# Deeper software pipelining of the TensorE norm sums, their use in the norms before the pool mixer, and a new pull schedule around the pool windows

A Trainium2 kernel in Tile, reviewed for correctness before it was run.

## The reference

~~~python
import math
import jax, jax.numpy as jnp
from jax import lax
import numpy as np
D_MODEL = 1024
BATCH = 1
SEQ = 128
DEPTH = 2
DEC_BATCH = 1
DEC_SEQ = 1024
PAST_LEN = 256
GRID_W = 64
N_EVEN = (DEPTH + 1) // 2
N_ODD = DEPTH // 2
DA_HEADS = 4
DA_QK = 64
DA_V = 2 * DA_QK
DA_WIDTH = DA_HEADS * DA_V
S5_WIDTH = D_MODEL - DA_WIDTH
S5_CH = 16
S5_GROUPS = S5_WIDTH // S5_CH
S5_STATE = 64
IN_WIDTH = 3 * DA_WIDTH + S5_WIDTH
POOL_WINDOWS = (2, 4, 8, 16)
POOL_GROUPS = len(POOL_WINDOWS)
POOL_CH = D_MODEL // POOL_GROUPS
FF_HIDDEN = 4 * D_MODEL
N_MOD = 6
ROPE_BASE = 10000.0
Q_BLOCK = 128
EPS = 1e-6
kernel_name = 'hybrid_diffattn_s5_pool_diffusion_step'
def rmsnorm(x, g):
    xf = x.astype(jnp.float32)
    y = xf * lax.rsqrt(jnp.mean(xf * xf, axis=-1, keepdims=True) + EPS)
    return y.astype(x.dtype) * g
def modulate(h, shift, scale):
    return h * (1 + scale) + shift
def axial_angles(L):
    rows = L // GRID_W
    row = jnp.repeat(jnp.arange(rows), GRID_W).astype(jnp.float32)
    col = jnp.tile(jnp.arange(GRID_W), rows).astype(jnp.float32)
    half = DA_QK // 2
    inv = 1.0 / (ROPE_BASE ** (jnp.arange(0, half, 2, dtype=jnp.float32) / half))
    return row[:, None] * inv, col[:, None] * inv
def rotate(seg, ang):
    cos = jnp.cos(ang)[None, :, None, None, :].astype(seg.dtype)
    sin = jnp.sin(ang)[None, :, None, None, :].astype(seg.dtype)
    x1, x2 = jnp.split(seg, 2, axis=-1)
    return jnp.concatenate([x1 * cos - x2 * sin, x2 * cos + x1 * sin], axis=-1)
def axial_rope(x):
    ang_r, ang_c = axial_angles(x.shape[1])
    half = DA_QK // 2
    return jnp.concatenate([rotate(x[..., :half], ang_r), rotate(x[..., half:], ang_c)], axis=-1)
def split_in(h, w_in):
    B, L, _ = h.shape
    z = h @ w_in
    q = z[..., :DA_WIDTH].reshape(B, L, DA_HEADS, 2, DA_QK)
    k = z[..., DA_WIDTH:2 * DA_WIDTH].reshape(B, L, DA_HEADS, 2, DA_QK)
    v = z[..., 2 * DA_WIDTH:3 * DA_WIDTH].reshape(B, L, DA_HEADS, DA_V)
    u = z[..., 3 * DA_WIDTH:]
    return q, k, v, u
def diff_lambda(lambda_qk, lam_init):
    lq1, lk1, lq2, lk2 = lambda_qk.astype(jnp.float32)
    return jnp.exp(jnp.sum(lq1 * lk1)) - jnp.exp(jnp.sum(lq2 * lk2)) + lam_init
def diff_attention(q, k, v, lam):
    B, Lq = q.shape[0], q.shape[1]
    nblk = Lq // Q_BLOCK
    scale = DA_QK ** -0.5
    qb = q.reshape(B, nblk, Q_BLOCK, DA_HEADS, 2, DA_QK).transpose(1, 0, 2, 3, 4, 5)
    def one_block(qblk):
        s = jnp.einsum('bqhmd,bkhmd->bhmqk', qblk, k).astype(jnp.float32) * scale
        p = jax.nn.softmax(s, axis=-1)
        w = p[:, :, 0] - lam * p[:, :, 1]
        return jnp.einsum('bhqk,bkhe->bqhe', w.astype(v.dtype), v)
    out = lax.map(one_block, qb)
    return out.transpose(1, 0, 2, 3, 4).reshape(B, Lq, DA_HEADS, DA_V)
def diff_head_out(o, subln_g, lam_init):
    B, L = o.shape[0], o.shape[1]
    o = rmsnorm(o, subln_g) * (1.0 - lam_init)
    return o.reshape(B, L, DA_WIDTH)
def s5_discretize(lam_re, lam_im, log_dt, b_re, b_im):
    lam_re = lam_re.astype(jnp.float32)
    lam_im = lam_im.astype(jnp.float32)
    dt = jnp.exp(log_dt.astype(jnp.float32))[:, None]
    mag = jnp.exp(lam_re * dt)
    ang = lam_im * dt
    a_re = mag * jnp.cos(ang)
    a_im = mag * jnp.sin(ang)
    den = lam_re * lam_re + lam_im * lam_im
    f_re = ((a_re - 1.0) * lam_re + a_im * lam_im) / den
    f_im = (a_im * lam_re - (a_re - 1.0) * lam_im) / den
    b_re = b_re.astype(jnp.float32)
    b_im = b_im.astype(jnp.float32)
    bb_re = f_re[..., None] * b_re - f_im[..., None] * b_im
    bb_im = f_re[..., None] * b_im + f_im[..., None] * b_re
    return a_re, a_im, bb_re, bb_im
def complex_affine_combine(e1, e2):
    a1r, a1i, b1r, b1i = e1
    a2r, a2i, b2r, b2i = e2
    return (a2r * a1r - a2i * a1i,
            a2r * a1i + a2i * a1r,
            a2r * b1r - a2i * b1i + b2r,
            a2r * b1i + a2i * b1r + b2i)
def s5_direction(uf, lam_re, lam_im, log_dt, b_re, b_im, c_re, c_im, h0, reverse):
    a_re, a_im, bb_re, bb_im = s5_discretize(lam_re, lam_im, log_dt, b_re, b_im)
    bu_re = jnp.einsum('blgh,gph->blgp', uf, bb_re)
    bu_im = jnp.einsum('blgh,gph->blgp', uf, bb_im)
    if h0 is not None:
        h0_re, h0_im = h0
        pos = -1 if reverse else 0
        bu_re = bu_re.at[:, pos].add(a_re * h0_re - a_im * h0_im)
        bu_im = bu_im.at[:, pos].add(a_re * h0_im + a_im * h0_re)
    elems = (jnp.broadcast_to(a_re, bu_re.shape), jnp.broadcast_to(a_im, bu_re.shape), bu_re, bu_im)
    _, _, h_re, h_im = lax.associative_scan(complex_affine_combine, elems, reverse=reverse, axis=1)
    y = (jnp.einsum('blgp,ghp->blgh', h_re, c_re.astype(jnp.float32))
         - jnp.einsum('blgp,ghp->blgh', h_im, c_im.astype(jnp.float32)))
    last = 0 if reverse else -1
    return y, h_re[:, last], h_im[:, last]
def s5_mixer(u, lam_re, lam_im, log_dt, b_re, b_im, c_re, c_im, d_skip, w_glu, h0):
    B, L, _ = u.shape
    uf = u.astype(jnp.float32).reshape(B, L, S5_GROUPS, S5_CH)
    ys, finals = [], []
    for dr in (0, 1):
        init = None if h0 is None else (h0[:, dr, :, :, 0].astype(jnp.float32), h0[:, dr, :, :, 1].astype(jnp.float32))
        y, fr, fi = s5_direction(uf, lam_re[dr], lam_im[dr], log_dt[dr], b_re[dr], b_im[dr],
                                 c_re[dr], c_im[dr], init, dr == 1)
        ys.append(y)
        finals.append(jnp.stack([fr, fi], axis=-1))
    y = (ys[0] + ys[1]).reshape(B, L, S5_WIDTH) + d_skip.astype(jnp.float32) * u.astype(jnp.float32)
    g = jax.nn.gelu(y).astype(u.dtype)
    out = g * jax.nn.sigmoid(g @ w_glu)
    state = jnp.stack(finals, axis=1).astype(u.dtype) if h0 is None else None
    return out, state
def pool_mixer(h, pool_w, pool_scale):
    B, L, D = h.shape
    hf = h.astype(jnp.float32)
    csum = jnp.concatenate([jnp.zeros((B, 1, D), jnp.float32), jnp.cumsum(hf, axis=1)], axis=1)
    t = jnp.arange(L)
    outs = []
    for g, w in enumerate(POOL_WINDOWS):
        lo = jnp.clip(t - w // 2, 0, L)
        hi = jnp.clip(t + w // 2, 0, L)
        seg = csum[..., g * POOL_CH:(g + 1) * POOL_CH]
        mean = (seg[:, hi] - seg[:, lo]) / (hi - lo).astype(jnp.float32)[None, :, None]
        outs.append(mean - hf[..., g * POOL_CH:(g + 1) * POOL_CH])
    z = jnp.stack(outs, axis=2).astype(h.dtype)
    z = jnp.einsum('blgc,gcd->blgd', z, pool_w).reshape(B, L, D)
    return z * pool_scale
def sq_relu_mlp(h, w1, w2):
    return jnp.square(jax.nn.relu(h @ w1)) @ w2
def setup_inputs(seed: int = 0) -> dict:
    key = jax.random.key(seed)
    ks = jax.random.split(key, 32)
    nrm = jax.random.normal
    f32 = jnp.float32
    lam_im_base = jnp.pi * jnp.arange(S5_STATE, dtype=f32)
    return {
        'x_prompt': nrm(ks[0], (BATCH, SEQ, D_MODEL), f32),
        'x_sample': nrm(ks[1], (DEC_BATCH, DEC_SEQ, D_MODEL), f32),
        'cache_k': nrm(ks[2], (DEC_BATCH, N_EVEN, PAST_LEN, DA_HEADS, 2 * DA_QK), f32),
        'cache_v': nrm(ks[3], (DEC_BATCH, N_EVEN, PAST_LEN, DA_HEADS, DA_V), f32),
        'state_s5': 0.5 * nrm(ks[4], (DEC_BATCH, N_EVEN, 2, S5_GROUPS, S5_STATE, 2), f32),
        'c': nrm(ks[5], (DEC_BATCH, D_MODEL), f32),
        'c_ctx': nrm(ks[6], (D_MODEL,), f32),
        'mod_w': 0.5 * D_MODEL ** -0.5 * nrm(ks[7], (DEPTH, D_MODEL, N_MOD * D_MODEL), f32),
        'mod_b': 0.01 * nrm(ks[8], (DEPTH, N_MOD * D_MODEL), f32),
        'norm_g': 1.0 + 0.02 * nrm(ks[9], (DEPTH, 2, D_MODEL), f32),
        'mix_w_in': D_MODEL ** -0.5 * nrm(ks[10], (N_EVEN, D_MODEL, IN_WIDTH), f32),
        'mix_w_out': D_MODEL ** -0.5 * nrm(ks[11], (N_EVEN, D_MODEL, D_MODEL), f32),
        'diff_lambda_qk': 0.1 * nrm(ks[12], (N_EVEN, 4, DA_QK), f32),
        'diff_subln_g': 1.0 + 0.02 * nrm(ks[13], (N_EVEN, DA_V), f32),
        's5_lambda_re': -0.5 + 0.01 * nrm(ks[14], (N_EVEN, 2, S5_GROUPS, S5_STATE), f32),
        's5_lambda_im': lam_im_base + 0.01 * nrm(ks[15], (N_EVEN, 2, S5_GROUPS, S5_STATE), f32),
        's5_log_dt': jax.random.uniform(ks[16], (N_EVEN, 2, S5_GROUPS), f32, math.log(1e-3), math.log(1e-1)),
        's5_b_re': (2 * S5_CH) ** -0.5 * nrm(ks[17], (N_EVEN, 2, S5_GROUPS, S5_STATE, S5_CH), f32),
        's5_b_im': (2 * S5_CH) ** -0.5 * nrm(ks[18], (N_EVEN, 2, S5_GROUPS, S5_STATE, S5_CH), f32),
        's5_c_re': (2 * S5_STATE) ** -0.5 * nrm(ks[19], (N_EVEN, 2, S5_GROUPS, S5_CH, S5_STATE), f32),
        's5_c_im': (2 * S5_STATE) ** -0.5 * nrm(ks[20], (N_EVEN, 2, S5_GROUPS, S5_CH, S5_STATE), f32),
        's5_d': nrm(ks[21], (N_EVEN, S5_WIDTH), f32),
        's5_w_glu': S5_WIDTH ** -0.5 * nrm(ks[22], (N_EVEN, S5_WIDTH, S5_WIDTH), f32),
        'pool_w': POOL_CH ** -0.5 * nrm(ks[23], (N_ODD, POOL_GROUPS, POOL_CH, POOL_CH), f32),
        'pool_scale': 1.0 + 0.02 * nrm(ks[24], (N_ODD, D_MODEL), f32),
        'ff_w1': D_MODEL ** -0.5 * nrm(ks[25], (DEPTH, D_MODEL, FF_HIDDEN), f32),
        'ff_w2': FF_HIDDEN ** -0.5 * nrm(ks[26], (DEPTH, FF_HIDDEN, D_MODEL), f32),
        'final_norm_g': 1.0 + 0.02 * nrm(ks[27], (D_MODEL,), f32),
    }
def reference(x_prompt, x_sample, cache_k, cache_v, state_s5, c, c_ctx, mod_w, mod_b, norm_g,
              mix_w_in, mix_w_out, diff_lambda_qk, diff_subln_g, s5_lambda_re, s5_lambda_im, s5_log_dt,
              s5_b_re, s5_b_im, s5_c_re, s5_c_im, s5_d, s5_w_glu, pool_w, pool_scale, ff_w1, ff_w2,
              final_norm_g):
    ctx = x_prompt
    lat = x_sample
    new_k, new_v, new_s = [], [], []
    for i in range(DEPTH):
        m_ctx = (jax.nn.silu(c_ctx) @ mod_w[i] + mod_b[i]).reshape(N_MOD, D_MODEL)
        m_lat = (jax.nn.silu(c) @ mod_w[i] + mod_b[i]).reshape(-1, N_MOD, 1, D_MODEL)
        hc = modulate(rmsnorm(ctx, norm_g[i, 0]), m_ctx[0], m_ctx[1])
        hl = modulate(rmsnorm(lat, norm_g[i, 0]), m_lat[:, 0], m_lat[:, 1])
        if i % 2 == 0:
            j = i // 2
            lam_init = 0.8 - 0.6 * math.exp(-0.3 * i)
            lam = diff_lambda(diff_lambda_qk[j], lam_init)
            s5p = (s5_lambda_re[j], s5_lambda_im[j], s5_log_dt[j], s5_b_re[j], s5_b_im[j],
                   s5_c_re[j], s5_c_im[j], s5_d[j], s5_w_glu[j])
            qc, kc, vc, uc = split_in(hc, mix_w_in[j])
            ac = diff_attention(qc, kc, vc, lam)
            sc, st_c = s5_mixer(uc, *s5p, None)
            oc = jnp.concatenate([diff_head_out(ac, diff_subln_g[j], lam_init), sc], axis=-1) @ mix_w_out[j]
            new_k.append(kc.reshape(kc.shape[0], kc.shape[1], DA_HEADS, 2 * DA_QK))
            new_v.append(vc)
            new_s.append(st_c)
            ql, kl, vl, ul = split_in(hl, mix_w_in[j])
            ql, kl = axial_rope(ql), axial_rope(kl)
            ck = cache_k[:, j].reshape(cache_k.shape[0], cache_k.shape[2], DA_HEADS, 2, DA_QK)
            k_all = jnp.concatenate([kl, ck], axis=1)
            v_all = jnp.concatenate([vl, cache_v[:, j]], axis=1)
            al = diff_attention(ql, k_all, v_all, lam)
            sl, _ = s5_mixer(ul, *s5p, state_s5[:, j])
            ol = jnp.concatenate([diff_head_out(al, diff_subln_g[j], lam_init), sl], axis=-1) @ mix_w_out[j]
        else:
            j = i // 2
            oc = pool_mixer(hc, pool_w[j], pool_scale[j])
            ol = pool_mixer(hl, pool_w[j], pool_scale[j])
        ctx = ctx + m_ctx[2] * oc
        lat = lat + m_lat[:, 2] * ol
        hc = modulate(rmsnorm(ctx, norm_g[i, 1]), m_ctx[3], m_ctx[4])
        hl = modulate(rmsnorm(lat, norm_g[i, 1]), m_lat[:, 3], m_lat[:, 4])
        ctx = ctx + m_ctx[5] * sq_relu_mlp(hc, ff_w1[i], ff_w2[i])
        lat = lat + m_lat[:, 5] * sq_relu_mlp(hl, ff_w1[i], ff_w2[i])
    y_prompt = rmsnorm(ctx, final_norm_g)
    y_sample = rmsnorm(lat, final_norm_g)
    new_cache_k = jnp.stack(new_k, axis=1)
    new_cache_v = jnp.stack(new_v, axis=1)
    new_state_s5 = jnp.stack(new_s, axis=1)
    return (y_prompt, y_sample, new_cache_k, new_cache_v, new_state_s5)
_drawn_inputs = setup_inputs
def setup_inputs(seed=0):
    import zlib
    import numpy as np
    out = dict(_drawn_inputs(seed))
    spreads = {}
    factors = {'cache_k': 3.481,
     'cache_v': 3.043,
     'norm_g': 2.937,
     'diff_lambda_qk': 5.08,
     'diff_subln_g': 21.899,
     's5_lambda_re': 63.629,
     's5_c_re': 24.424,
     's5_c_im': 24.096,
     'pool_scale': 75.742,
     'final_norm_g': 31.514,
     'state_s5': 8.0}
    for name, (base, spread) in spreads.items():
        noise = np.random.default_rng([zlib.crc32(name.encode()), seed]).standard_normal(out[name].shape)
        drawn = base * np.exp(spread * noise) if base else spread * noise
        out[name] = __import__('jax').numpy.asarray(drawn.astype(out[name].dtype))
    for name, factor in factors.items():
        out[name] = (out[name] * factor).astype(out[name].dtype)
    return out
~~~

## The kernel before

This version passed the check below.

Parts that the change does not touch are left out, as marked.

~~~python
import math
import numpy as np
import concourse.bass as bass
import concourse.tile as tile
from concourse import mybir
from concourse.masks import make_identity
F32 = mybir.dt.float32
F32R = mybir.dt.float32r
I32 = mybir.dt.int32
AF = mybir.ActivationFunctionType
ALU = mybir.AluOpType
AX = mybir.AxisListType
PSUM = bass.MemoryType.PSUM
DRAM = bass.MemoryType.DRAM
D = 1024
KT = 8
TL, TX = 1024, 128
NTOK = TL + TX
NB = 3
BN = 384
BX = BN + 2
HEADS = 4
PAST = 256
KEYS = TL + PAST
G = 32
C8 = 8
NCL, NCX = TL // C8, TX // C8
CX0 = NCL + 2
UC = CX0 + NCX
NPS = 3 * G + 256 + 2 * KT
SLOTS = UC + 1
BBN = 512 + 4 * UC
FF = 4096
NFF = FF // 128
EPS = 1e-6
RB = 3
CV = 5
SC = lambda n: (0, 0) if n < 4 else (2, 2)
PIN = "TPVSA"
PINA = "T"
L0 = (3,)
MI = 4
CMB = "A"
SO = 1
FP = ((), (), ())
TS = 4
T0 = 1
TABV = (0,)
SH1 = 3
YV = (0,)
GF = (True, True)
SQV = ()
SQP = ()
LS = 4
NS = 22
KH = (0, 3)
KN = {5: 0, 32: 3}
NP = 2
NQ = 0
MODT = (0, 1, 2, 3, 4, 5, 10, 11)
MODV = ((24, 40),)
TB = 3
MB = 2
LAM_INIT = 0.8 - 0.6 * math.exp(-0.3 * 0)
WINDOWS = (2, 4, 8, 16)
MAGIC = 12582912.0
SEGS = [[(0, BN, 0)], [(0, BN, 0)], [(0, 256, 0), (256, BN, 1)]]
def build(nc, tc, a, o, probe=None):
# ... lines 69 to 80 left out
    V, A, T, P, S_ = (Engine(n, e) for n, e in (("V", nc.vector), ("A", nc.scalar), ("T", nc.tensor),
# ... lines 82 to 87 left out
    class Pool:
        def __init__(self, name, side=None, space=None, waits="tile"):
# ... lines 90 to 96 left out
            self.cm = tc.tile_pool(**kw)
            self.p = self.cm.__enter__()
        def __call__(self, shape, dt, name, bufs=1, tag=None):
            return self.p.tile(shape, dt, name=name, tag=tag or name, bufs=bufs)
# ... lines 101 to 115 left out
    K = Pool("consts", side="left")
# ... lines 117 to 119 left out
    V.memset(ones32, 1.0)
    selbc = K([128, 128], F32, "selbc")
    V.memset(selbc, 0.0)
    for j in range(4):
        V.memset(selbc[32 * j:32 * j + 1, :], 1.0 / D)
    epsc = K([128, 1], F32, "epsc")
    V.memset(epsc, EPS)
# ... lines 127 to 144 left out
    W = Pool("W", side="left")
# ... lines 146 to 149 left out
    WA = [Pool("WA", side="left")]
    WB = [2]
    GB = [2]
    YB = [3]
    H = Pool("H", side="left")
    UR = Pool("u", side="left")
    ar8, ai8, ar16, ai16 = (UR([128, 2, G], F32, nm) for nm in ("ar8", "ai8", "ar16", "ai16"))
    def u_tile():
        return UR([128, C8, UC], F32, "U", bufs=4)
# ... lines 159 to 165 left out
    IT = Pool("inT", side="right")
    inT = IT([128, G, 2, 128], F32, "inT")
    S = Pool("s5p", side="right")
# ... lines 169 to 179 left out
    def mod_steps(layer, n, rawp=None, resp=None):
        gp = lambda shape, nm: psn(shape, F32, nm, bufs=GB[0], tag="g")
        pm = []
        raws = {}
# ... lines 184 to 216 left out
    last_ms = [None]
    def norm_sums(sq):
        ps = psn([128, BN], F32, "nps", bufs=GB[0], tag="g")
        for k in range(KT):
            g = k % 4
            T.matmul(ps[32 * g:32 * g + 32], ones32, sq[:, k], start=k < 4, stop=k >= 4, tile_position=(0, 32 * g))
        s4 = scratch()
        A.activation(s4, ps, AF.Copy)
        pb = psn([128, BN], F32, "npb", bufs=GB[0], tag="g")
        T.matmul(pb, selbc, s4, start=True, stop=True)
        return pb
    def norm_root(pb, y, u):
        A.activation(y, pb, AF.Ln, bias=epsc)
        A.activation(y, y, AF.Exp, scale=-0.5)
        tt(V, u, y, y, ALU.mult)
        stt(V, u, pb, epsc, u, ALU.add, ALU.mult)
        V.tensor_scalar(u, u, -0.5, 1.5, op0=ALU.mult, op1=ALU.add)
        tt(V, y, y, u, ALU.mult)
# ... lines 235 to 245 left out
    parts = lambda t: [t[:, k] for k in range(t.shape[1])]
    def weights(src, shape, scale=None, nm="w", nb=None, pool=None):
        return split(load_raw(src, shape), shape, scale, nm, nb, pool)
    def load_raw(src, shape):
        raw = raw_tile(shape)
        dma(raw, src)
        return raw
    def split(raw, shape, scale=None, nm="w", nb=None, pool=None):
        pool, nb = pool or WA[0], nb or WB[0]
        hi = pool(shape, F32R, nm + "h", bufs=nb)
        lo = pool(shape, F32R, nm + "l", bufs=nb)
        if scale is None:
            A.activation(hi, raw, AF.Copy)
# ... lines 259 to 285 left out
    def squares_x(b, ks):
        if b not in sqs:
            sqs[b] = H([128, KT, BX if b else BN], F32, f"sq{b}", tag=f"hi{min(b + 1, 2)}")[:, :, :BN]
        for k in ks:
            if (b, k) in SQV:
# ... lines 291 to 295 left out
    def sums(b):
        return norm_sums(sqs[b])
    def root(b, pb):
        ys.append(norm_root(pb, H([128, BN], F32, f"y{b}"), scratch()))
    def split_x(b):
        hi, lo = H([128, KT, BX if b == 2 else BN], F32R, f"hi{b}"), []
# ... lines 302 to 326 left out
    wr.append(load_raw(a["w_in"][1], [128, KT, 128]))
    wu.append(split(wr[0], [128, KT, 128]))
    with tc.issue_after(last_ms[0].ins):
        load_x(1, dma2)
    act = split_x(0)
    wu.append(split(wr[1], [128, KT, 128]))
    def expf(y, x, n):
        t = S([128, 36], F32, "ex_t")[:, :n]
# ... lines 335 to 482 left out
    U = [u_tile() for i in range(4)]
    when = iter(((0, 1), (2,), (3,), (4, 5), (6,), (7,)))
    for pair in range(2):
        us_ = []
        for i in range(2 * pair, 2 * pair + 2):
            if i >= 2:
                wu.append(weights(a["w_in"][i], [128, KT, 128]))
            usm = S([128, C8, UC], F32, "usm", bufs=2)
            V.memset(usm[:, :, NCL:CX0], 0.0)
# ... lines 492 to 512 left out
    R = Pool("mix", side="left")
    ST = R([128, G, 2, SLOTS], F32, "ST").rearrange("p g r s -> p r g s")
# ... lines 515 to 527 left out
    def proj_split(i):
        if i < 12:
            wq[i] = split(wq[i], [128, KT, 128], scale=0.125 if i % 3 == 0 else None)
    proj_load(0)
    proj_split(0)
# ... lines 533 to 556 left out
    RP = Pool("rope", side="right")
# ... lines 558 to 699 left out
    def out_tiles(oc):
        if oc % 2 == 0:
            m = UR([128, BBN], F32, "mE", tag="bb")
            ori = S3([128, 2, 4, 128], F32, "ori", tag="craw")
            return (ori[:, 0], ori[:, 1]), m[:, :512].rearrange("p (g x) -> p g x", g=4), (
                UR([128, 2, 2, UC], F32, "E", tag="pout"), m[:, 512:].rearrange("p (r g c) -> p r g c", r=2, g=2))
        ori = [S3([128, 4, 128], F32, nm, tag="in_ri", bufs=2) for nm in ("orr", "oii")]
        return ori, S3([128, 4, 128], F32, "mt"), [W([128, 2, 2, UC], F32, "E", tag="raw", bufs=2) for _ in range(2)]
    def out_load(oc, ori, mt):
# ... lines 709 to 733 left out
    def load_head(h):
        Q = [HB([128, NTOK], F32R, f"Q{m}", bufs=2) for m in range(2)]
# ... lines 736 to 788 left out
    def post(n):
        oc = n + 1 - NS
        if 0 <= oc < 8:
            assert step[0] >= NCL // 2
            for g2 in range(2):
                carry(V, 4 * oc + 2 * g2, 2, 2, *(RP([128, 2, 2, UC // 2], F32, nm) for nm in ("sc1", "sc2")))
        oc = n - NS
        if 0 <= oc < 8:
# ... lines 797 to 801 left out
    for i in range(12):
# ... lines 803 to 807 left out
        for b in (2, 0, 1):
# ... lines 809 to 817 left out
            if n == NS + 9:
# ... lines 819 to 821 left out
                HB = Pool("heads", side="right")
                KL = [[HB([128, KEYS + TX], F32R, f"Kl{j}{m}") for m in range(2)] for j in range(2)]
# ... lines 824 to 847 left out
    BA = Pool("blkA", side="left")
    ga = [BA([128, KT, BX], F32R, "blk", bufs=3) for _ in range(NB)]
    AT = Pool("att", side="right")
# ... lines 851 to 853 left out
    SP = [pS([128, KEYS], F32, f"SP{m}") for m in range(2)]
# ... lines 855 to 858 left out
    def scores(i, m):
# ... lines 860 to 862 left out
        if m == 0:
            cur[i] = (AT([128, 2], F32, "nm", bufs=2), AT([128, 1], F32, "ll", bufs=2), [])
        nm, ll, ee = cur[i]
        if qb < 8:
            cuts, n, k0 = ((0, 512), (512, 1024), (1024, KEYS)), KEYS, 0
# ... lines 868 to 875 left out
    def exps(i, m):
        nm, ll, ee = cur[i]
        n = KEYS if work[i][1] < 8 else TX
        e = AT([128, KEYS], F32, f"e{m}", bufs=4 - 2 * m)
        sum_ = ll[:, 0:1] if m else hd[work[i][0]][4][:, work[i][1]:work[i][1] + 1]
        last_set[0] = A.activation(e[:, :n], SP[m][:, 0:n], AF.Exp, bias=nm[:, m:m + 1], accum_out=sum_)
        ee.append(e[:, :n])
    def ratio(i):
# ... lines 884 to 904 left out
    def values(t, i):
# ... lines 906 to 923 left out
        def squares():
            if i >= 0:
                of, vv = ofs[h]
                V.scalar_tensor_tensor(RP([128, 128], F32, "sq", tag="sc1"), of[:, qb], 1.0, of[:, qb], op0=ALU.mult,
                                       op1=ALU.mult, accum_out=vv[:, 3, qb:qb + 1])
        return copies, squares
    def head_norm(h):
# ... lines 931 to 944 left out
        for b in range(NB):
# ... lines 946 to 948 left out
            yield
            pb = pT([128, 4, 128], F32, "tp", bufs=2)
            for j in range(3):
                T.transpose(pb[:, j], ob[:, j], ident)
            og = rp([128, 3, 128], F32, "og")
            A.activation(og, pb[:, :3], AF.Copy, scale=sgc)
            dma(cS[h][:, b * BN:(b + 1) * BN], og.rearrange("p j q -> p (j q)"))
    sgc = AT([128, 1], F32, "sgc")
# ... lines 957 to 1033 left out
            exps(i, 0)
        if SO and i >= 2:
            next(side, None)
        if 1 <= i <= nw:
            combine(i - 1)
        if i < nw:
            exps(i, 1)
        if not SO and i >= 2:
            next(side, None)
        done = values(t, v) if t >= 0 else None
        if norms and next(norms[0], 0) == 0:
            norms.pop(0)
        if v >= 1 and work[v - 1][1] == 8:
            norms.append(head_norm(work[v - 1][0]))
        if i < nw:
            if qb == 3 and h + 1 < HEADS:
                loads = load_head(h + 1)
            if loads:
                next(loads, None)
    done[0]()
    done[1]()
    pinned.clear()
    norms.append(head_norm(HEADS - 1))
    for g in norms + [side]:
        for _ in g:
            pass
    for b in range(NB):
        so = []
        for i in range(4):
            p = SP[i % 2][:, :BN]
            mm3(p, wgl[i], (parts(ga[b][:, 0:4, :BN]), parts(ga[b][:, 4:8, :BN])), 4)
            st_ = HB([128, KEYS], F32, "sgo", tag=("Kd0", "Kd1")[(4 * b + i) % 2], bufs=2)
            sg, s = st_[:, 0:BN], st_[:, BN:2 * BN]
            last_set[0] = A.activation(sg, p, AF.Tanh, scale=0.5)
            tt(V, s, ga[b][:, i, :BN], ga[b][:, 4 + i, :BN], ALU.add)
            V.tensor_scalar(sg, sg, 0.5, 0.5, op0=ALU.mult, op1=ALU.add)
            tt(V, s, s, sg, ALU.mult)
            so.append(s)
        for i in range(4):
            A.activation(ga[b][:, i, :BN], so[i], AF.Copy)
            tt(V, ga[b][:, 4 + i, :BN], so[i], ga[b][:, i, :BN], ALU.subtract)
    pT.close()
    pS.close()
    AT.close()
    HB.close()
    RP.close()
    pinned.update(PINA)
    XP = Pool("xp", side="left")
    BB = Pool("blkB", side="left")
    HP = Pool("hid", side="right")
    V.memset(selbc, 1.0 / D)
    psn = Pool("ps2", side="left", space=PSUM)
    GB[0] = 2
    YB[0] = 3
    with tc.issue_after(last_set[0].ins):
        lnexp = table_set("natural_log_exp_and_others")
    tc_ln = tc.issue_after(lnexp.ins)
    tc_ln.__enter__()
    WA[0] = Pool("W1", side="right")
    W2 = Pool("W2", side="right")
    WB[0] = 3
    p1 = lambda shape: psn(shape, F32, "p1", bufs=2)
    p2 = lambda shape: psn(shape, F32, "p2", bufs=4)
    hid = lambda shape, dt, nm: HP(shape, dt, nm, bufs=4)
    cb = HP([128, 2, D], F32, "cb")
    def kinds():
        for r in range(2):
            for hf in range(2):
                p = p1([128, 512])
                for k in range(4):
                    T.matmul(p[:, 128 * k:128 * k + 128], csil[:, 4 * hf + k, r:r + 1].to_broadcast([128, 128]),
                             ident, start=True, stop=True)
                A.activation(cb[:, r, 512 * hf:512 * hf + 512], p, AF.Copy)
    nv = [0]
    def mod_vec(layer, t):
        raw = raw_tile([128, D])
        dma(raw, a["mod_v"][nv[0]])
        nv[0] += 1
        for r in range(2):
            V.scalar_tensor_tensor(HP([128, D], F32, "mj"), raw, 1.0, cb[:, r], op0=ALU.mult, op1=ALU.mult,
                                   accum_out=modc[layer][:, t, r:r + 1])
    def mod_bias(layer, t0, t1):
        m = modc[layer][:, t0:t1]
        tt(V, m, m, modb[:, layer, t0:t1, None].to_broadcast([128, t1 - t0, 2]), ALU.add)
    x, ah = [], []
    blk2 = lambda: (BA([128, KT, BX], F32R, "blk", bufs=3), BB([128, KT, BX], F32R, "blk", bufs=3))
    for b in range(NB):
        t = BB([128, KT, BX], F32R, "blk", bufs=3)
        for k in range(4):
            src = hid([128, BN], F32, ("ph", "pl")[k % 2])
            dma(src, cS[k][:, b * BN:(b + 1) * BN])
            A.activation(t[:, k, :BN], src, AF.Copy)
            tt(V, t[:, 4 + k, :BN], src, t[:, k, :BN], ALU.subtract)
        ah.append(t)
        x.append(XP([128, KT, BN], F32, f"x{b}"))
        dma(x[b], a["x"][b])
    def mm_cat(p, w, b):
        n = 0
        for k in (4, 5, 6, 7, 0, 1, 2, 3):
            t, j = (ah[b], k) if k < 4 else (ga[b], k - 4)
            for wi, xi in ((0, 0), (0, 1), (1, 0)):
                T.matmul(p, w[wi][:, k], t[:, 4 * xi + j, :BN], start=n == 0, stop=n == 23)
                n += 1
    def add_to(b, k, p, gate):
        for s0, s1, r in SEGS[b]:
            stt(V, x[b][:, k, s0:s1], p[:, s0:s1], gate[:, k, r:r + 1], x[b][:, k, s0:s1], ALU.mult, ALU.add)
    rr = [None] * NB
    h1, nps, rooted, halved = [], [], set(), set()
    def pull(n=1):
        for _ in range(n):
            if nps and next(nps[0], 0) == 0:
                nps.pop(0)
    def until(what, i, b):
        while (i, b) not in what:
            pull()
    def begin(g):
        next(g)
        nps.append(g)
    def summer(b, acc, e):
        def square(k):
            if k == 0:
                A.activation(acc, x[b][:, k], AF.Square)
            else:
                sq = HP([128, BN], F32, "r", bufs=2)
                A.activation(sq, x[b][:, k], AF.Square)
                tt(e, acc, acc, sq, ALU.add)
        def means():
            pb = psn([128, BN], F32, "npb", bufs=GB[0], tag="g")
            T.matmul(pb, selbc, acc, start=True, stop=True)
            return pb
        return square, means
    def tensor_sums(b):
        pb = psn([128, BN], F32, "npb", bufs=GB[0], tag="g")
        sq = []
        def square(k):
            if k < KT:
                t = HP([128, BN], F32, "r", bufs=2)
                A.activation(t, x[b][:, k], AF.Square)
                sq.append(t)
            if k:
                T.matmul(pb, selbc, sq[k - 1], start=k == 1, stop=k == KT)
        def means():
            square(KT)
            return pb
        return square, means
    def norm_gen(i, b, out, order, e, lead):
        hi, lo = blk2()
        out.append((hi, lo))
        y = rr[b] = HP([128, BN], F32, "y", bufs=YB[0])
        square, means = tensor_sums(b) if e is T else summer(b, y, e)
        def split_(k):
            gains(i, b, k, *(parts(t[:, k:k + 2]) for t in (x[b], hi, lo)))
            if b == 0 and k == KT - 2:
                shift_columns(modc[i // 2][:, 24 * (i % 2):24 * (i % 2) + 8], hi, lo)
            if k == KT - 2:
                halved.add((i, b))
        if order == "both":
            for k in range(KT):
                square(k)
                if k % 2:
                    split_(k - 1)
                yield
        if order == "split":
            for k in range(0, KT, 2):
                split_(k)
                yield
        if order != "both":
            for k in range(0, KT, 2):
                square(k)
                if e is T:
                    yield
                square(k + 1)
                yield
        for _ in range(0 if e is T else lead):
            yield
        pb = means()
        yield
        norm_root(pb, y, HP([128, BN], F32, "s", bufs=2))
        rooted.add((i, b))
        if order == "sums":
            for k in range(0, KT, 2):
                yield
                split_(k)
    wo = {}
    order = [(d, b) for d in range(6) for b in range(NB)] + [(d, b) for b in range(NB) for d in range(6, KT)]
    t0, t1 = MODV[0]
    for n, (d, b) in enumerate(order):
        if n == 3:
            kinds()
        for t in range(t0 + 4 * (n - 4) // 3, min(t0 + 4 * (n - 3) // 3, t1)) if n >= 4 else ():
            mod_vec(0, t)
            if t == t1 - 1:
                mod_bias(0, t0, t1)
                scale_vec(1)
        for dd in range(d, min(d + 2, KT)):
            if dd not in wo:
                wo[dd] = weights(a["w_out"][dd], [128, KT, 128], nm="w2", nb=3, pool=W2)
        p = p2([128, BN])
        mm_cat(p, wo[d], b)
        add_to(b, d, p, modc[0][:, 16:24])
        if d == KT - 1:
            begin(norm_gen(1, b, h1, "split", V, 3))
        pull(3)
    def mlp(layer, h, after, extra=None):
        gate = modc[layer][:, 40:48]
        prev = None
        y = list(rr)
        def second(w2, b, hd_, post=None):
            for d in range(KT):
                p = p2([128, BN])
                n = 0
                for j in range(2):
                    for wi, hi_ in ((0, 0), (0, 1), (1, 0)):
                        T.matmul(p, w2[j][wi][:, d], hd_[j][hi_], start=n == 0, stop=n == 5)
                        n += 1
                add_to(b, d, p, gate)
                if post:
                    next(post)
                    if layer and d in (1, 3):
                        next(nps[1])
                pull()
        for c in range(NFF // 2):
            w1 = [weights(a["w1"][layer, 2 * c + j], [128, KT, 128]) for j in range(2)]
            w2 = []
            for j in range(2):
                raw = raw_tile([128, KT, 128])
                dma(raw, a["w2"][layer, 2 * c + j].rearrange("p (k m) -> p k m", k=KT))
                hi = W2([128, KT, 128], F32R, "w2h", bufs=3)
                lo = W2([128, KT, 128], F32R, "w2l", bufs=3)
                A.activation(hi, raw, AF.Copy)
                tt(V, lo, raw, hi, ALU.subtract)
                w2.append((hi, lo))
            cf = []
            for b in range(NB):
                hh, ps = [], []
                def products(j):
                    n = BX if b == 0 else BN
                    ps.append(p1([128, BX]))
                    mm3(ps[j][:, :n], w1[j], [parts(t[:, :, :n]) for t in h[b]], KT)
                    pull(2 if c == 0 else 1)
                if c == 0:
                    until(halved, 2 * layer + 1, b)
                    products(0)
                    products(1)
                    until(rooted, 2 * layer + 1, b)
                for j in range(2):
                    if c:
                        products(j)
                    if layer and c == NFF // 2 - 1 and b == 2 and j == 0:
                        for _ in range(KT - 1):
                            next(nps[1])
                    p = ps[j]
                    if b == 0:
                        cf.append(HP([128, 2], F32, "cf", bufs=6))
                        V.tensor_copy(cf[j], p[:, BN:BX])
                    r = HP([128, BN], F32, "r", bufs=2)
                    tt(V, r, p[:, :BN], y[b], ALU.mult)
                    for s0, s1, q in SEGS[b]:
                        A.activation(r[:, s0:s1], r[:, s0:s1], AF.Relu, bias=cf[j][:, q:q + 1])
                    ph = hid([128, BN], F32R, "ph")
                    A.activation(ph, r, AF.Square)
                    s = HP([128, BN], F32, "s", bufs=2)
                    tt(V, s, r, r, ALU.mult)
                    pl = hid([128, BN], F32R, "pl")
                    tt(V, pl, s, ph, ALU.subtract)
                    hh.append((ph, pl))
                if extra is not None:
                    extra(c, b)
                if prev is not None:
                    second(*prev)
                    if c == NFF // 2 - 1 and b > 0:
                        after(b - 1)
                prev = (w2, b, hh)
                if layer and c == NFF // 2 - 1 and b == 1:
                    second(*prev)
                    after(1)
                    prev = None
        last = after(NB - 1)
        second(*prev, last)
        if layer:
            for _ in range(4):
                next(last)
            nps.insert(0, last)
        else:
            nps.append(last)
    hs = []
    def after_mlp0(b):
        if b == 0:
            scale_vec(2)
            scale_vec(3)
            tt(V, gps, modc[1][:, 16:24], pscale[:, :, None].to_broadcast([128, KT, 2]), ALU.mult)
        if b < 2:
            begin(norm_gen(2, b, hs, "split", V, 8))
        else:
            return norm_gen(2, b, hs, "both", V, 8)
    def mods_1(c, b):
        if c < 12:
            for t in ((0, 1), (2,), (3,))[b]:
                mod_vec(1, 4 * c + t)
            if c == 11 and b == 2:
                mod_bias(1, 0, 48)
    mlp(0, h1, after_mlp0, mods_1)
    mx = HP([128, 2 * D], F32, "mx", tag="cb")
    band = mx[:, 0:512].rearrange("p (g t) -> p g t", g=4)
    dma(band, a["band"])
    pws = [weights(a["pool_w"][i], [128, 4, 256], nm="w2", nb=3, pool=W2) for i in range(2)]
    yn = list(rr)
    def shift_products(r):
        c = (HP([128, D], F32, "mj") if r else mx[:, 1024:]).rearrange("p (g t) -> p g t", g=4)
        for gp in range(2):
            p = p1([128, 2, 256])
            for gi in range(2):
                n = 0
                for kk in range(2):
                    for hi_, wi in ((0, 0), (0, 1), (1, 0)):
                        T.matmul(p[:, gi], hs[0][hi_][:, 4 * gp + 2 * gi + kk, BN + r:BN + r + 1].to_broadcast([128, 128]),
                                 pws[gp][wi][:, 2 * gi + kk], start=n == 0, stop=n == 5)
                        n += 1
            A.activation(c[:, 2 * gp:2 * gp + 2], p, AF.Copy)
        return c
    csh = [None, None]
    def window_products(i):
        s0 = 112 * i if i < 9 else TL
        b, e = divmod(s0, BN)
        until(rooted, 2, b)
        if e + 128 > BN:
            until(rooted, 2, b + 1)
        if i in (0, SH1):
            csh[i > 0] = shift_products(int(i > 0))
        if e + 128 <= BN:
            yr = yn[b][0:1, e:e + 128]
        else:
            yr = HP([1, 128], F32, "yr")
            V.tensor_copy(yr[:, 0:BN - e], yn[b][0:1, e:BN])
            V.tensor_copy(yr[:, BN - e:128], yn[b + 1][0:1, 0:128 - BN + e])
        py = psn([128, 1], F32, "py", bufs=GB[0], tag="g")
        T.matmul(py, yr, ones32[0:1, 0:1], start=True, stop=True)
        yc = HP([128, 1], F32, "yc", bufs=3)
        A.activation(yc, py, AF.Copy)
        if e + 128 <= BN:
            ht = [t[:, :, e:e + 128] for t in hs[b]]
        else:
            ht = [raw_tile([128, KT, 128], F32R) for _ in range(2)]
            n = BN - e
            for j in range(2):
                V.tensor_copy(ht[j][:, :, 0:n], hs[b][j][:, :, e:BN])
                V.tensor_copy(ht[j][:, :, n:128], hs[b + 1][j][:, :, 0:128 - n])
        ys = []
        for gp in range(2):
            p = p1([128, 2, 256])
            for gi in range(2):
                g = 2 * gp + gi
                n = 0
                for kk in range(2):
                    for hi_, wi in ((0, 0), (0, 1), (1, 0)):
                        T.matmul(p[:, gi], ht[hi_][:, 2 * g + kk], pws[gp][wi][:, 2 * gi + kk], start=n == 0, stop=n == 5)
                        n += 1
            for gi in range(2):
                yt = hid([128, 256], F32, ("ph", "pl")[gi])
                cs_ = csh[i == 9][:, 2 * gp + gi]
                if (gi + 2 * gp) in YV:
                    stt(V, yt, p[:, gi], yc, cs_, ALU.mult, ALU.add)
                else:
                    A.activation(yt, p[:, gi], AF.Copy, scale=yc)
                    tt(P, yt, yt, cs_, ALU.add)
                ys.append(yt)
        return ys
    def window_means(i, ys):
        s0 = 112 * i if i < 9 else TL
        c0, c1 = (8 if 0 < i < 9 else 0), (120 if i < 8 else 128)
        for hf in range(2):
            p = p2([128, 4, 128])
            for d in range(4):
                g = 2 * hf + d // 2
                T.matmul(p[:, d, c0:c1], ys[g][:, 128 * (d % 2):128 * (d % 2) + 128], band[:, g, c0:c1],
                         start=True, stop=True)
            for d in range(4):
                dd = 4 * hf + d
                t0 = s0 + c0
                while t0 < s0 + c1:
                    b_ = t0 // BN
                    t1 = min(s0 + c1, (b_ + 1) * BN)
                    xs = x[b_][:, dd, t0 - b_ * BN:t1 - b_ * BN]
                    r = int(i == 9)
                    stt(V, xs, p[:, d, t0 - s0:t1 - s0], gps[:, dd, r:r + 1], xs, ALU.mult, ALU.add)
                    t0 = t1
    h2 = []
    ws = [window_products(0)]
    for i in range(10):
        if i < 9:
            ws.append(window_products(i + 1))
        window_means(i, ws[i])
        if i in (3, 6, 9):
            begin(norm_gen(3, i // 3 - 1, h2, "split" if i == 9 else "sums", T, 8))
        pull(6 if i else 0)
    def final_gen(b):
        y = HP([128, BN], F32, "y", bufs=YB[0])
        if b < 2:
            square, means = summer(b, y, V)
            for k in range(KT):
                square(k)
                yield
            pb = means()
        else:
            pb = psn([128, BN], F32, "npb", bufs=GB[0], tag="g")
            for k in range(-2, KT):
                if k >= 0:
                    sq = HP([128, BN], F32, "r", bufs=2)
                    A.activation(sq, x[b][:, k], AF.Square)
                    T.matmul(pb, selbc, sq, start=k == 0, stop=k == KT - 1)
                yield
        yield
        norm_root(pb, y, HP([128, BN], F32, "s", bufs=2))
        for k in range(KT):
            xk = x[b][:, k]
            stt(V, xk, xk, ng[:, 4, k:k + 1], y, ALU.mult, ALU.mult)
            dma(o["y"][b][:, k], xk)
            yield
    def final(b):
        if b < 2:
            begin(final_gen(b))
        else:
            return final_gen(b)
    mlp(1, h2, final)
    while nps:
        pull()
        nps.reverse()
    tc_ln.__exit__(None, None, None)
    W2.close()
    WA[0].close()
    HP.close()
    psn.close()
    BB.close()
    XP.close()
    BA.close()
    W.close()
    K.close()
    dr.close()
def rope_perm():
    p = np.zeros(128, np.int64)
    for m in range(2):
        for half in range(2):
            for r in range(16):
                i = m * 32 + half * 16 + r
                p[i] = m * 64 + half * 32 + r
                p[i + 64] = m * 64 + half * 32 + r + 16
    return p
def rope_tables():
    half = 32
    inv = (1.0 / (10000.0 ** (np.arange(0, half, 2, dtype=np.float32) / np.float32(half)))).astype(np.float32)
    t = np.arange(TL)
    pos = [(t // 64).astype(np.float32), (t % 64).astype(np.float32)]
    cos = np.ones((128, NTOK), np.float32)
    sin = np.zeros((128, NTOK), np.float32)
    for m in range(2):
        for hf in range(2):
            for r in range(16):
                i = m * 32 + hf * 16 + r
                ang = (pos[hf] * inv[r]).astype(np.float32)
                c, s = np.cos(ang).astype(np.float32), np.sin(ang).astype(np.float32)
                cos[i, :TL] = cos[i + 64, :TL] = c
                sin[i, :TL] = -s
                sin[i + 64, :TL] = s
    return cos, sin
def band_table():
    e = np.zeros((128, 4, 128), np.float32)
    for g, w in enumerate(WINDOWS):
        for t in range(128):
            lo, hi = max(t - w // 2, 0), min(t + w // 2, 128)
            e[lo:hi, g, t] = np.float32(1.0) / np.float32(hi - lo)
            e[t, g, t] -= np.float32(1.0)
    return e
def layouts(inp):
    c = lambda x: np.ascontiguousarray(x)
    a = {}
    tok = np.concatenate([inp["x_sample"][0], inp["x_prompt"][0]], 0)
    a["x"] = c(tok.reshape(NB, BN, KT, 128).transpose(0, 3, 2, 1))
    sel2 = np.zeros((128, 2), np.float32)
    for j in range(4):
        sel2[32 * j, 0] = sel2[32 * j + 1, 1] = 1.0
    dp = lambda x: x[0].transpose(0, 2, 1).reshape(128, G)
    ldt = np.broadcast_to(inp["s5_log_dt"][0][:, None, :], (2, 64, G)).reshape(128, G)
    a["pack"] = c(np.concatenate([
        dp(inp["s5_lambda_re"]), dp(inp["s5_lambda_im"]), ldt,
        np.broadcast_to(inp["diff_lambda_qk"][0].reshape(1, 256), (128, 256)),
        np.stack([inp["c"][0], inp["c_ctx"]], -1).reshape(KT, 128, 2).transpose(1, 0, 2).reshape(128, 2 * KT),
        inp["mod_b"].reshape(2, 48, 128).transpose(2, 0, 1).reshape(128, 96),
        np.concatenate([inp["norm_g"].reshape(4, D), inp["final_norm_g"][None]], 0)
        .reshape(5, KT, 128).transpose(2, 0, 1).reshape(128, 5 * KT),
        inp["pool_scale"][0].reshape(KT, 128).T,
        inp["diff_subln_g"][0][:, None],
        inp["s5_d"][0].reshape(4, 128).T,
        inp["state_s5"][0, 0].transpose(0, 2, 3, 1).reshape(128, 2 * G),
        sel2], 1))
    b = np.stack([inp["s5_b_re"][0], inp["s5_b_im"][0]], 0)
    a["s5_b"] = c(b.transpose(1, 3, 0, 2, 4).reshape(128, 2, G, 16))
    cc = np.stack([inp["s5_c_re"][0], inp["s5_c_im"][0]], 0)
    a["s5_c"] = c(cc.transpose(1, 4, 0, 2, 3).reshape(128, 2, G, 16))
    mw = inp["mod_w"]
    a["mod_w"] = c(mw[0].reshape(4, 2, 128, 12, 512).transpose(3, 0, 2, 1, 4)[list(MODT)])
    a["mod_v"] = c(np.concatenate([mw[0][:, 128 * t0:128 * t1].T for t0, t1 in MODV] + [mw[1].T]).reshape(-1, 128, D))
    perm = rope_perm()
    win = inp["mix_w_in"][0]
    tiles = [win[:, 1536 + 128 * i:1536 + 128 * i + 128] for i in range(4)]
    for h in range(HEADS):
        tiles.append(win[:, 128 * h:128 * h + 128][:, perm])
        tiles.append(win[:, 512 + 128 * h:512 + 128 * h + 128][:, perm])
        tiles.append(win[:, 1024 + 128 * h:1024 + 128 * h + 128])
    sta = lambda w: w.reshape(-1, 128, 128).transpose(1, 0, 2)
    a["w_in"] = c(np.stack([sta(w) for w in tiles]))
    wo = inp["mix_w_out"][0]
    a["w_out"] = c(np.stack([sta(wo[:, 128 * d:128 * d + 128]) for d in range(KT)]))
    wg = inp["s5_w_glu"][0]
    a["w_glu"] = c(np.stack([sta(wg[:, 128 * d:128 * d + 128]) for d in range(4)]))
    a["w1"] = c(inp["ff_w1"].reshape(2, KT, 128, NFF, 128).transpose(0, 3, 2, 1, 4))
    a["w2"] = c(inp["ff_w2"].reshape(2, NFF, 128, D))
    pw = inp["pool_w"][0].reshape(2, 2, 2, 128, 256)
    a["pool_w"] = c(pw.transpose(0, 3, 1, 2, 4).reshape(2, 128, 4, 256))
    a["cos"], a["sin"] = rope_tables()
    a["band"] = band_table()
    a["cache_k"] = c(inp["cache_k"][0, 0].transpose(1, 2, 0)[:, perm])
    a["cache_v"] = c(inp["cache_v"][0, 0].reshape(2, 128, HEADS, 128).transpose(2, 1, 0, 3).reshape(HEADS, 128, PAST))
    return a
OUTS = {"y": (NB, 128, KT, BN), "nk": (HEADS, 128, TX), "nv": (HEADS, 128, TX), "ns": (128, 2, G)}
def results(r):
    c = np.ascontiguousarray
    tok = r["y"].transpose(0, 3, 2, 1).reshape(NTOK, D)
    perm = rope_perm()
    nk = np.empty_like(r["nk"])
    nk[:, perm] = r["nk"]
# ... lines 1564 to 1566 left out
def kernel(**inputs):
# ... lines 1568 to 1572 left out
    a = {n: nc.dram_tensor(f"in_{n}_dram", v.shape, mybir.dt.from_np(v.dtype), kind="ExternalInput").ap()
         for n, v in arrays.items()}
    o = {n: nc.dram_tensor(f"out_{n}_dram", s, F32, kind="ExternalOutput").ap() for n, s in OUTS.items()}
# ... lines 1576 to 1580 left out
~~~

## The change

The sum of squares behind an RMS norm can be accumulated by TensorE into one PSUM bank instead of being added up on VectorE. The change moves blocks 1 and 2 of the norm before the pool mixer to that path and drops the lead that block 2 no longer needs. Each accumulating matmul now trails its square by two steps, so TensorE does not wait on ScalarE. Pulls are moved to the first two windows so that the roots are ready in time, and the second pool weight goes to the other weight pool to relieve the first.

~~~diff
--- before.py
+++ after.py
@@ -1165,16 +1165,17 @@
     def tensor_sums(b):
         pb = psn([128, BN], F32, "npb", bufs=GB[0], tag="g")
         sq = []
         def square(k):
+            if k > 1:
+                T.matmul(pb, selbc, sq[k - 2], start=k == 2, stop=k == KT + 1)
             if k < KT:
                 t = HP([128, BN], F32, "r", bufs=2)
                 A.activation(t, x[b][:, k], AF.Square)
                 sq.append(t)
-            if k:
-                T.matmul(pb, selbc, sq[k - 1], start=k == 1, stop=k == KT)
         def means():
             square(KT)
+            square(KT + 1)
             return pb
         return square, means
     def norm_gen(i, b, out, order, e, lead):
         hi, lo = blk2()
@@ -1322,11 +1323,11 @@
             scale_vec(2)
             scale_vec(3)
             tt(V, gps, modc[1][:, 16:24], pscale[:, :, None].to_broadcast([128, KT, 2]), ALU.mult)
         if b < 2:
-            begin(norm_gen(2, b, hs, "split", V, 8))
+            begin(norm_gen(2, b, hs, "split", T if b else V, 8))
         else:
-            return norm_gen(2, b, hs, "both", V, 8)
+            return norm_gen(2, b, hs, "both", T, 0)
     def mods_1(c, b):
         if c < 12:
             for t in ((0, 1), (2,), (3,))[b]:
                 mod_vec(1, 4 * c + t)
@@ -1335,9 +1336,9 @@
     mlp(0, h1, after_mlp0, mods_1)
     mx = HP([128, 2 * D], F32, "mx", tag="cb")
     band = mx[:, 0:512].rearrange("p (g t) -> p g t", g=4)
     dma(band, a["band"])
-    pws = [weights(a["pool_w"][i], [128, 4, 256], nm="w2", nb=3, pool=W2) for i in range(2)]
+    pws = [weights(a["pool_w"][0], [128, 4, 256], nm="w2", nb=3, pool=W2), weights(a["pool_w"][1], [128, 4, 256])]
     yn = list(rr)
     def shift_products(r):
         c = (HP([128, D], F32, "mj") if r else mx[:, 1024:]).rearrange("p (g t) -> p g t", g=4)
         for gp in range(2):
@@ -1424,9 +1425,9 @@
             ws.append(window_products(i + 1))
         window_means(i, ws[i])
         if i in (3, 6, 9):
             begin(norm_gen(3, i // 3 - 1, h2, "split" if i == 9 else "sums", T, 8))
-        pull(6 if i else 0)
+        pull((13, 5)[i] if i < 2 else 6)
     def final_gen(b):
         y = HP([128, BN], F32, "y", bufs=YB[0])
         if b < 2:
             square, means = summer(b, y, V)
~~~

## The check

The check is the build for the chip, then a run in the instruction-level simulator with its race detector on. The run must end, and the outputs must be finite and agree with the reference within bounds. The ways it can end:

A. it passes
B. a data race: two accesses to the same memory (SBUF, PSUM or DRAM) that nothing orders, a PSUM bank conflict among them
C. a semaphore race: a wait that different increments can meet, or an increment or clear that is not ordered with a wait and can change what the wait sees
D. deadlock or hang: instructions wait on each other for ever, whether the build finds the cycle, the simulator stops, or the run times out
E. NaN or inf turns up in an output or on the way
F. wrong values: finite, but they differ from the reference by more than the check allows
G. a read of memory that was never written or still holds another tile's data, or an access out of bounds
H. the build refuses the kernel: no space, an operand or instruction that the hardware rules do not allow, or a check of the builder such as low-precision accumulation
I. the chip stops the program with an error

## The review, before the run

The greatest risk is the two-slot tag `"r"`. It is shared by `tensor_sums`, `summer`, `final_gen` and the MLP's `r`. The other ordering fact is `pinned.update(PINA)` with `PINA = "T"`. The wrapper that acts on it is not shown, but it reads as TensorE issuing in code order for the whole tail.

**`tensor_sums` alone.** `square(k)` emits the matmul on `sq[k - 2]` before it takes the tile for `sq[k]`, so two slots suffice within one generator. Start is at k=2 (`sq[0]`) and stop at k=9 (`sq[7]`). `means()` calls `square(8)` and `square(9)`, so all eight squares are summed. The cost is that between any two steps from `square(1)` on, two squares wait for matmuls not yet emitted. That is every slot of `"r"`. With the old lag of one, a slot stayed free for other users.

**End of `mlp(0)`.**
- Norm (2,0) needs 18 `next` calls: 4 splits, 4 square pairs, 8 lead, means, root.
- It gets 1 from `begin`, 2 from products, 8 in `second` for block 1, and 7 in the last `second`. It ends at d=6.
- The d=7 pull gives (2,1) its second `next`, which is a split.
- Meanwhile `next(post)` has run (2,2), order "both", eight times. Its last `square(7)` emitted the matmul on `sq[5]`, so `sq[6]` and `sq[7]` hold both `"r"` slots.
- `nps.append(last)` puts (2,2) behind (2,1).

**Window 0.** `pull((13, 5)[i] ...)` gives 13 pulls. Twelve finish (2,1), including all its squares and matmuls. Only the thirteenth reaches (2,2)'s `means()`, which emits the matmuls on its `sq[6]` and `sq[7]`.

The cycle is as follows. The activation into (2,1)'s `sq[0]` needs an `"r"` slot. The slots are released by (2,2)'s two matmuls. Those stand behind (2,1)'s matmuls in TensorE's order, and the first of these needs that `sq[0]`. Nothing else can free a slot.

**Start of `mlp(1)`, a second place.** Norm (3,2) gets 1 + 6 `next` calls at i=9, then 2 + 2 from the two `products` calls of block 0, so 11. Calls 5 to 11 are `square(0)` to `square(6)`, leaving `sq[5]` and `sq[6]` pending. The MLP's `r = HP([128, BN], F32, "r", bufs=2)` for block 0 then finds no slot.

Block 1's `products(0)` needs a `p1` bank (`bufs=2`). Both banks await the `tt(V, r, p...)` reads. The matmul on `sq[5]` comes only after that product. This is a cycle again, and the old lag avoided it.

**Checked and found safe:**
- PSUM: `g` 2, `p1` 2 and `p2` 4 make eight banks. (2,2)'s `npb` holds one `g` slot from d=2. (2,0)'s `npb`, the two `py` tiles and (2,1)'s `npb` use the other in turn.
- Accumulation: each sum owns its whole bank, so its start flag cannot clear another group's bits, in line with the Trainium skill's PSUM page.
- Weights: `[128, 4, 256]` has the bytes of `[128, KT, 128]`. `pws[1]` takes one of three `wh`/`wl` slots and leaves two for `mlp(1)`'s first `w1` pair.
- Roots: window 3 asks for (2,1) through `until(rooted, 2, b + 1)`, and `yn = list(rr)` is taken after all three `y` tiles exist.
- `y` has three slots; on the TensorE path it is first written in `norm_root`.
- Numerics: `selbc` is 1/D everywhere, so eight accumulated products give the mean square in fp32.

The least trusted place is the pair of pending squares across generators: (2,2)'s last two while (2,1) runs first. If TensorE were free to reorder, the ready matmuls could go early and the version would pass. The pinning argues against that, and a slot cycle is found at build time.

A 13%, B 1%, C 1%, D 80%, E 1%, F 1%, G 1%, H 2%, I 0%.

Forecast: D

## The result

The version deadlocked.

~~~text
DeadlockException: Deadlock detected!
Tile blk_15471 (needed by I-15649, InstActivation from kernel.py::76) is waiting for a slot of tag 'blk' (without tag= or offset=, a tile's tag is its name) of pool 'blkA' (bufs=3); all of that tag's slots are held by blk_14730, blk_14907, blk_14924.
Tile r_15208 (needed by I-15209, InstActivation from kernel.py::76) is waiting for a slot of tag 'r' (without tag= or offset=, a tile's tag is its name) of pool 'hid' (bufs=2); all of that tag's slots are held by r_15025, r_15044.
Tile raw_15948 (needed by I-15949, InstDMACopy from kernel.py::76) is waiting for a slot of tag 'raw' (without tag= or offset=, a tile's tag is its name) of pool 'W' (bufs=2); all of that tag's slots are held by raw_15344, raw_15584.
Tile raw1_15585 (needed by I-15588, InstTensorCopy from kernel.py::76) is waiting for a slot of tag 'raw1' (without tag= or offset=, a tile's tag is its name) of pool 'W' (bufs=1); all of that tag's slots are held by raw1_15343.
If the tiles on a line above must be live at the same time, raise bufs= for their tag or give some of them another tag.
  line 1577, in kernel: with tile.TileContext(nc) as tc:
~~~

## The repair

A later version passed the same check. Against the failing version:

~~~diff
--- before.py
+++ after.py
@@ -1318,21 +1318,21 @@
         else:
             nps.append(last)
     hs = []
     def after_mlp0(b):
         if b == 0:
             scale_vec(2)
             scale_vec(3)
             tt(V, gps, modc[1][:, 16:24], pscale[:, :, None].to_broadcast([128, KT, 2]), ALU.mult)
         if b < 2:
-            begin(norm_gen(2, b, hs, "split", T if b else V, 8))
+            begin(norm_gen(2, b, hs, "split", V, 2 if b else 8))
         else:
-            return norm_gen(2, b, hs, "both", T, 0)
+            return norm_gen(2, b, hs, "both", V, 8)
     def mods_1(c, b):
         if c < 12:
             for t in ((0, 1), (2,), (3,))[b]:
                 mod_vec(1, 4 * c + t)
             if c == 11 and b == 2:
                 mod_bias(1, 0, 48)
     mlp(0, h1, after_mlp0, mods_1)
     mx = HP([128, 2 * D], F32, "mx", tag="cb")
     band = mx[:, 0:512].rearrange("p (g t) -> p g t", g=4)
@@ -1419,19 +1419,19 @@
                     stt(V, xs, p[:, d, t0 - s0:t1 - s0], gps[:, dd, r:r + 1], xs, ALU.mult, ALU.add)
                     t0 = t1
     h2 = []
     ws = [window_products(0)]
     for i in range(10):
         if i < 9:
             ws.append(window_products(i + 1))
         window_means(i, ws[i])
         if i in (3, 6, 9):
-            begin(norm_gen(3, i // 3 - 1, h2, "split" if i == 9 else "sums", T, 8))
+            begin(norm_gen(3, i // 3 - 1, h2, "split" if i == 9 else "sums", V if i == 9 else T, 8))
         pull((13, 5)[i] if i < 2 else 6)
     def final_gen(b):
         y = HP([128, BN], F32, "y", bufs=YB[0])
         if b < 2:
             square, means = summer(b, y, V)
             for k in range(KT):
                 square(k)
                 yield
             pb = means()
~~~

## Which parts matter

Each of these was run through the same check:

- only the part of the repair at lines 1327 to 1329 (from `begin(norm_gen(2, b, hs, "split", T if b else V, 8))`) of the failing version: deadlocked ("DeadlockException: Deadlock detected! / Tile raw1_16766 (needed by I-16767, InstDMACopy from kernel.py::76) is waiting for a slot of tag 'raw1' (without tag= or offset=, a tile's tag is its name) of pool 'W' (bufs=1); all of that tag's slots are held by raw1_16338. / Tile wh_16340 (needed by I-16342, InstActivation from kernel.py::76) is waiting for a slot of tag 'wh' (without tag= or offset=, a tile's tag is its name) of pool 'W1' (bufs=3); all of that tag's slots are held by wh_15948, wh_15954, wh_16334.")
- only the part of the repair at lines 1428 to 1428 (from `begin(norm_gen(3, i // 3 - 1, h2, "split" if i == 9 else "sums", T, 8)`) of the failing version: deadlocked, as before

## Why

At the first place the fault joins two edits. In `tensor_sums`, the new `T.matmul(pb, selbc, sq[k - 2], ...)` trails its square by two steps, so a paused generator leaves two squares with no matmul emitted yet. Tag `"r"` has `bufs=2`, so those two fill it. `after_mlp0` then puts norms (2,1) and (2,2) on this path together.

**Code order, first place.**
1. The last `second` of `mlp(0)` calls `next(post)` eight times. Norm (2,2) emits `square(0)` to `square(7)`; its last matmul is on `sq[5]`. `sq[6]` and `sq[7]` hold the slots.
2. `nps.append(last)` queues (2,2) behind (2,1), which has had two of its 14 `next` calls.
3. In window 0, `pull((13, 5)[i] if i < 2 else 6)` runs (2,1)'s remaining 12, squares and matmuls included. The thirteenth emits (2,2)'s two pending matmuls.

The holders come first, then the waiter, (2,1)'s `sq[0]`, then the matmuls that would release the holders. Those matmuls stand behind (2,1)'s matmul on `sq[0]` on TensorE, and that needs the tile that has no slot. The cycle needs TensorE held to code order. The wrapper behind `PINA = "T"` is left out above, but the deadlock agrees with such an order.

**The message.** `r_15208` waits on `r_15025` and `r_15044`. Code from `square(6)` to `square(7)` gives one activation, `norm_root` of (2,0) with its `"s"` tile (7), one `p2` tile, six matmuls, two `add_to` operations, one matmul on `sq[5]`, and then the tile itself. That is 19, the distance printed. The printed code creates no `"r"` tile between `square(7)` and (2,1)'s `sq[0]` (the body of `gains` is left out), so the waiter fits that tile. Counting on from it through the rest of the pulls, window 2 and the start of window 3 gives 15343, the printed number of window 3's `raw1` tile.

The other lines follow from the stall. `blk_15471` fits norm (3,0) waiting for the three `hs` blocks in pool `blkA`. Only windows 3 and 6 straddle a block (336 and 288, plus 128, exceed 384). They account for the two `raw`/`raw1` pairs.

**Second place.** The run with only lines 1327 to 1329 repaired still deadlocked. The holders `wh_15948` and `wh_15954`, six numbers apart like one `weights` call, then `wh_16334`, fit the first `w1` pair of `mlp(1)` never being released. By the code, (3,2) has had 11 calls when block 0's `r` is taken: `sq[5]` and `sq[6]` hold both slots. Block 1's `products(0)` follows and needs a `p1` bank. Both banks wait for reads that need `r`, and the matmul on `sq[5]` comes after that product. The text printed for this run names no `r` or `p1` tile, so this second cycle rests on the trace.

**The repair.** `V` for (2,1) and (2,2) removes the first cycle. `V if i == 9 else T` removes the second. On that path `summer` emits the add right after each square, so no square stays pending across a yield. Neither part suffices alone: the run with only line 1428 deadlocked as before. This cures the ordering and does not merely silence the check.

Line 1428 asked for `T` in the version that passed too, so there the new lag is the likeliest cause. The two-step lag, the 13/5/6 pulls and the move of `pws[1]` all stay in the passing version. They are sound beside the repaired lines, and `pws[1]` holds none of the slots named.

Not settled: whether the change of lead to 2 matters, and whether the old one-step lag with `T` on these norms would pass. Three or four `"r"` slots might also break both cycles, if space allows. All three are not run.

## On a chip

No program reaches the chip: the exception is raised during the build at `with tile.TileContext(nc) as tc:`. If the same order and slot waits were emitted by hand with semaphores, the engines would wait for ever. The Trainium skill's page "Debugging Trainium Hangs" names an unsatisfiable set of dependencies or semaphore waits as a usual cause of a kernel-level hang.

## The review in hindsight

The review was right in letter and in cause. The deciding step was to count `next` calls per generator and ask which squares had no matmul emitted when another user of `"r"` came in code order. It wrote that "`sq[6]` and `sq[7]` hold both `"r"` slots" and that the activation into (2,1)'s `sq[0]` is the waiter. The message shows exactly one `r` waiter with two holders, and the distance between the holders fits those two squares.

It also found the second place, norm (3,2) at the start of `mlp(1)`. The run with only the first part of the repair bears out that a second deadlock stands, and its `wh` holders fit that place, although the text printed for it shows only `wh` and `raw1`.

Its dependence on TensorE being held to code order was stated as a reading of `PINA`. With the wrapper left out above, that was as far as the code allowed. Its remark that "the old lag avoided it" fits the version that passed with `T` on that norm, but the old lag was not run with the other edits. No real flaw is visible.

## What to carry to other kernels

When a producer and consumer are spaced further apart in emission, count the tiles that have been written but whose releasing instruction is not yet emitted at each yield, and compare that with `bufs` for the tag. If the count equals `bufs`, any other user of the tag that comes between in code order can close a cycle once the consuming engine keeps code order. Trace every caller of the changed helper, including unchanged ones: here repairing the calls in `after_mlp0` alone left a second deadlock.
